# Reload of the saved residual for the second layer norm: DMA split, placement and semaphores

A Trainium2 kernel in raw Bass, reviewed for correctness before it was run.

## The reference

~~~python
import math
import jax, jax.numpy as jnp
from jax import lax
import numpy as np
D_MODEL = 1024
BATCH = 1
SEQ = 512
DEPTH = 1
DEC_BATCH = 8
DEC_SEQ = 16
PAST_LEN = 512
CHUNK = 64
D_CONV = 1024
CONV_W = 3
N_RET_HEADS = 4
RET_DK = 256
RET_DV = 512
D_RET_QK = N_RET_HEADS * RET_DK
D_RET_V = N_RET_HEADS * RET_DV
D_FF = 2816
ROPE_BASE = 10000.0
LN_EPS = 1e-5
GN_EPS = 1e-6
ALPHA = (2 * DEPTH) ** 0.25
BETA = (8 * DEPTH) ** -0.25
SPLITS = (D_CONV, D_CONV, D_CONV, D_RET_QK, D_RET_QK, D_RET_V, D_RET_V, D_MODEL, D_MODEL)
D_IN = sum(SPLITS)
kernel_name = "hybrid_shortconv_retention_macaron_deepnorm_step"
def layer_norm(x, g, b):
    xf = x.astype(jnp.float32)
    mu = xf.mean(-1, keepdims=True)
    var = jnp.square(xf - mu).mean(-1, keepdims=True)
    return ((xf - mu) * lax.rsqrt(var + LN_EPS)).astype(x.dtype) * g + b
def swiglu(x, w_up, w_down):
    a, b = jnp.split(x @ w_up, 2, axis=-1)
    return (jax.nn.silu(a) * b) @ w_down
def rotary(x, pos):
    half = x.shape[-1] // 2
    inv_freq = ROPE_BASE ** (-jnp.arange(half, dtype=jnp.float32) / half)
    ang = pos[:, None] * inv_freq[None, :]
    cos = jnp.cos(ang)[None, :, None, :].astype(x.dtype)
    sin = jnp.sin(ang)[None, :, None, :].astype(x.dtype)
    x1, x2 = x[..., :half], x[..., half:]
    return jnp.concatenate([x1 * cos - x2 * sin, x1 * sin + x2 * cos], axis=-1)
def retention_log_gamma():
    return jnp.log(1.0 - 2.0 ** (-5.0 - jnp.arange(N_RET_HEADS, dtype=jnp.float32)))
def retention_block(q, k, v, S, lg):
    L = q.shape[1]
    idx = jnp.arange(L, dtype=jnp.float32)
    diff = idx[:, None] - idx[None, :]
    decay = jnp.where(diff[None] >= 0,
                      jnp.exp(lg[:, None, None] * jnp.maximum(diff, 0.0)[None]), 0.0)
    scores = jnp.einsum('blhd,bmhd->bhlm', q, k) * decay[None]
    intra = jnp.einsum('bhlm,bmhe->blhe', scores, v)
    cross_dec = jnp.exp(lg[None, :] * (idx[:, None] + 1.0))
    cross = jnp.einsum('blhd,bhde->blhe', q, S) * cross_dec[None, :, :, None]
    k_dec = k * jnp.exp(lg[None, :] * (L - 1.0 - idx[:, None]))[None, :, :, None]
    S_new = jnp.exp(lg * L)[None, :, None, None] * S + jnp.einsum('blhd,blhe->bhde', k_dec, v)
    return intra + cross, S_new
def retention_seq(q, k, v, S0):
    lg = retention_log_gamma()
    B, T, H, _ = q.shape
    if T <= CHUNK:
        return retention_block(q, k, v, S0, lg)
    n = T // CHUNK
    def to_chunks(a):
        return a.reshape(B, n, CHUNK, H, a.shape[-1]).swapaxes(0, 1)
    def step(S, qkv):
        qc, kc, vc = qkv
        o, S = retention_block(qc, kc, vc, S, lg)
        return S, o
    S_fin, o = lax.scan(step, S0, (to_chunks(q), to_chunks(k), to_chunks(v)))
    o = o.swapaxes(0, 1).reshape(B, T, H, o.shape[-1])
    return o, S_fin
def short_conv(u, buf, w):
    T = u.shape[1]
    ext = jnp.concatenate([buf.astype(u.dtype), u], axis=1)
    y = sum(ext[:, j:j + T] * w[j] for j in range(CONV_W))
    return y, ext[:, -(CONV_W - 1):]
def mixer(x, pos, conv_buf, S0, w_in, conv_w, w_conv_br, w_ret_br, w_out):
    B, T, _ = x.shape
    offsets = np.cumsum(SPLITS)[:-1].tolist()
    cb, cc, ch, q, k, v, g, gc, gr = jnp.split(x @ w_in, offsets, axis=-1)
    yc, new_buf = short_conv(cc * ch, conv_buf, conv_w)
    y_conv = (cb * yc) @ w_conv_br
    qh = rotary(q.reshape(B, T, N_RET_HEADS, RET_DK), pos).astype(jnp.float32)
    kh = (rotary(k.reshape(B, T, N_RET_HEADS, RET_DK), pos) * (RET_DK ** -0.5)).astype(jnp.float32)
    vh = v.reshape(B, T, N_RET_HEADS, RET_DV).astype(jnp.float32)
    o, S_new = retention_seq(qh, kh, vh, S0.astype(jnp.float32))
    mu = o.mean(-1, keepdims=True)
    var = jnp.square(o - mu).mean(-1, keepdims=True)
    o = ((o - mu) * lax.rsqrt(var + GN_EPS)).astype(x.dtype).reshape(B, T, D_RET_V)
    y_ret = (o * jax.nn.silu(g)) @ w_ret_br
    m = jax.nn.sigmoid(gc) * y_conv + jax.nn.sigmoid(gr) * y_ret
    return m @ w_out, new_buf, S_new.astype(x.dtype)
def layer(x, pos, conv_buf, S0, ln1_g, ln1_b, ffn1_w_up, ffn1_w_down, w_in, conv_w, w_conv_br,
          w_ret_br, w_out, ln2_g, ln2_b, ffn2_w_up, ffn2_w_down, ln3_g, ln3_b):
    x = layer_norm(ALPHA * x + 0.5 * swiglu(x, ffn1_w_up, ffn1_w_down), ln1_g, ln1_b)
    h, new_buf, S_new = mixer(x, pos, conv_buf, S0, w_in, conv_w, w_conv_br, w_ret_br, w_out)
    x = layer_norm(ALPHA * x + h, ln2_g, ln2_b)
    x = layer_norm(ALPHA * x + 0.5 * swiglu(x, ffn2_w_up, ffn2_w_down), ln3_g, ln3_b)
    return x, new_buf, S_new
def setup_inputs(seed: int = 0) -> dict:
    key = jax.random.key(seed)
    ks = jax.random.split(key, 24)
    f32 = jnp.float32
    def nrm(k, shape, scale):
        return jax.random.normal(k, shape, f32) * scale
    def gain(k):
        return 1.0 + nrm(k, (DEPTH, D_MODEL), 0.02)
    def bias(k):
        return nrm(k, (DEPTH, D_MODEL), 0.02)
    col_scale = jnp.concatenate([
        jnp.full((n,), BETA if i in (2, 5) else 1.0, f32) for i, n in enumerate(SPLITS)])
    return {
        "x_prompt": nrm(ks[0], (BATCH, SEQ, D_MODEL), 1.0),
        "x_sample": nrm(ks[1], (DEC_BATCH, DEC_SEQ, D_MODEL), 1.0),
        "cache_conv": nrm(ks[2], (DEPTH, DEC_BATCH, CONV_W - 1, D_CONV), 1.0),
        "state_ret": nrm(ks[3], (DEPTH, DEC_BATCH, N_RET_HEADS, RET_DK, RET_DV), 1.0),
        "ln1_g": gain(ks[4]),
        "ln1_b": bias(ks[5]),
        "ffn1_w_up": nrm(ks[6], (DEPTH, D_MODEL, 2 * D_FF), D_MODEL ** -0.5),
        "ffn1_w_down": nrm(ks[7], (DEPTH, D_FF, D_MODEL), BETA * D_FF ** -0.5),
        "w_in": nrm(ks[8], (DEPTH, D_MODEL, D_IN), D_MODEL ** -0.5) * col_scale,
        "conv_w": nrm(ks[9], (DEPTH, CONV_W, D_CONV), CONV_W ** -0.5),
        "w_conv_br": nrm(ks[10], (DEPTH, D_CONV, D_MODEL), BETA * D_CONV ** -0.5),
        "w_ret_br": nrm(ks[11], (DEPTH, D_RET_V, D_MODEL), BETA * D_RET_V ** -0.5),
        "w_out": nrm(ks[12], (DEPTH, D_MODEL, D_MODEL), BETA * D_MODEL ** -0.5),
        "ln2_g": gain(ks[13]),
        "ln2_b": bias(ks[14]),
        "ffn2_w_up": nrm(ks[15], (DEPTH, D_MODEL, 2 * D_FF), D_MODEL ** -0.5),
        "ffn2_w_down": nrm(ks[16], (DEPTH, D_FF, D_MODEL), BETA * D_FF ** -0.5),
        "ln3_g": gain(ks[17]),
        "ln3_b": bias(ks[18]),
    }
def reference(x_prompt, x_sample, cache_conv, state_ret, ln1_g, ln1_b, ffn1_w_up, ffn1_w_down,
              w_in, conv_w, w_conv_br, w_ret_br, w_out, ln2_g, ln2_b, ffn2_w_up, ffn2_w_down,
              ln3_g, ln3_b):
    Bp, Tp, _ = x_prompt.shape
    Ts = x_sample.shape[1]
    pos_p = jnp.arange(Tp, dtype=jnp.float32)
    pos_s = PAST_LEN + jnp.arange(Ts, dtype=jnp.float32)
    yp, ys = x_prompt, x_sample
    conv_p, ret_p, conv_s, ret_s = [], [], [], []
    for l in range(DEPTH):
        params = (ln1_g[l], ln1_b[l], ffn1_w_up[l], ffn1_w_down[l], w_in[l], conv_w[l],
                  w_conv_br[l], w_ret_br[l], w_out[l], ln2_g[l], ln2_b[l], ffn2_w_up[l],
                  ffn2_w_down[l], ln3_g[l], ln3_b[l])
        buf0 = jnp.zeros((Bp, CONV_W - 1, D_CONV), x_prompt.dtype)
        S0 = jnp.zeros((Bp, N_RET_HEADS, RET_DK, RET_DV), jnp.float32)
        yp, cbp, sp = layer(yp, pos_p, buf0, S0, *params)
        ys, cbs, ss = layer(ys, pos_s, cache_conv[l], state_ret[l], *params)
        conv_p.append(cbp)
        ret_p.append(sp)
        conv_s.append(cbs)
        ret_s.append(ss)
    conv_prompt = jnp.stack(conv_p)
    ret_prompt = jnp.stack(ret_p)
    conv_sample = jnp.stack(conv_s)
    ret_sample = jnp.stack(ret_s)
    return (yp, ys, conv_prompt, ret_prompt, conv_sample, ret_sample)
_drawn_inputs = setup_inputs
def setup_inputs(seed=0):
    import zlib
    import numpy as np
    out = dict(_drawn_inputs(seed))
    spreads = {}
    factors = {'ln2_g': 2.717, 'ln2_b': 2.836, 'ln3_g': 2.875, 'ln3_b': 2.903}
    for name, (base, spread) in spreads.items():
        noise = np.random.default_rng([zlib.crc32(name.encode()), seed]).standard_normal(out[name].shape)
        drawn = base * np.exp(spread * noise) if base else spread * noise
        out[name] = __import__('jax').numpy.asarray(drawn.astype(out[name].dtype))
    for name, factor in factors.items():
        out[name] = (out[name] * factor).astype(out[name].dtype)
    return out
~~~

## The kernel before

This version passed the check below.

Parts that the change does not touch are left out, as marked.

~~~python
from contextlib import ExitStack
import concourse.bass as bass
import numpy as np
from concourse import mybir
D = 1024
NP, NS_, TS = 512, 8, 16
NT = NP + NS_ * TS
TT = NT // 128
PT = NP // 128
HALF = NT // 2
KT = D // 128
D_FF = 2816
FT = D_FF // 128
PAIRS = 10
GROUPS = (2, 4, 4, 4, 4, 4)
H, DK, DV = 4, 256, 512
PAST_LEN = 512
ALPHA = 2.0 ** 0.25
LN_EPS, GN_EPS = 1e-5, 1e-6
ROPE_BASE = 10000.0
EARLY = 3
FIRST_UNITS = 3
FIRST_HI = 4
IDLE_START, IDLE_TILE, IDLE_UNITS, IDLE_LATE = 24, 16, 16, 16
LEAD = 1
X_PIECES = [(half, range(k, k + 2)) for half in range(2) for k in range(0, KT, 2)]
NSPL = 3
FFN_CHUNKS = 4 + FT
QUADS = 2 * PAIRS
NQRAW = 2
HEAD_CHUNKS = 12
GATE_UNITS = 6
CHUNKS = 2 * FFN_CHUNKS + GATE_UNITS + KT + H * HEAD_CHUNKS + KT
HEAD_BANKS = 72
PROJECTIONS = [(what, j) for j, gates in enumerate((("gc1", "gr1"), ("gc2", "gr2"), ("gc3",), ()))
               for what in ("cc", "ch", "q", "k") + gates + ("cb",)]
QUAD_COUNT = (QUADS, len(PROJECTIONS), QUADS)
QUAD_START = (0, QUADS, QUADS + len(PROJECTIONS))
QUAD_GROUP = (4, len(PROJECTIONS), 4)
PROJ = QUAD_START[1]
PROJ_BANKS = 2 * 4 + 3 * QUADS + 2 * TT * len(GROUPS) + 2 * TT + 2 * 4
HEADS_BANKS = PROJ_BANKS + 3 * len(PROJECTIONS) + 1 + 2 * 2 + 2 * KT
# ... lines 43 to 58 left out
GATES = gates_made(len(PROJECTIONS) - 1) + 2
HT_S, HT_M, HT_Q, HT_K, HT_G, HT_W = 0, 512, 640, 768, 773, 776
# ... lines 61 to 70 left out
SLOT = {A11: 0, S12: 1, A12: 3, S3: 4, A22: 5, S4: 6}
# ... lines 72 to 85 left out
PLACE = [{item: n for n, item in enumerate(operand_order(stage))} for stage in range(3)]
# ... lines 87 to 99 left out
LINK = [{item: n for n, item in enumerate(chain_order(stage))} for stage in range(3)]
# ... lines 101 to 117 left out
def build_layer(nc, a):
    f32, f32r = mybir.dt.float32, mybir.dt.float32r
    ALU, ACT = mybir.AluOpType, mybir.ActivationFunctionType
    ctx = ExitStack()
    with ctx:
        def sb(name, shape, dt=f32):
            return ctx.enter_context(nc.sbuf_tensor(name, shape, dt))
        def sem(name):
            return ctx.enter_context(nc.semaphore(name))
# ... lines 127 to 165 left out
        th, tl = fm.take("th", [128, 4, 4 * HALF], f32r), fm.take("tl", [128, 4, 4 * HALF], f32r)
        t32 = nc.alloc_sbuf_tensor_at("t32", [128, 4, 4 * HALF], f32, offset=fm.at - 4 * 16 * HALF)
        qs = fm.take("quad_s", [128, 4, 512])
        h_at = fm.at
        hh = fm.take("hh", [128, max(GROUPS), NT], f32r)
        hl = fm.take("hl", [128, max(GROUPS), NT], f32r)
        xin = Region(h_at).take("xin", [128, KT, NT])
        ct = [nc.alloc_sbuf_tensor_at(f"ct{n}", [128, 4, NT], f32, offset=at + 4 * HALF)
              for n, at in enumerate((xh_at, xl_at))]
        def quad_tile(n):
            return ct[n][:, :, 0:HALF]
        pm = Region(h_at)
        ccbuf, cy = pm.take("ccbuf", [128, 4, HALF]), pm.take("cy", [128, 4, HALF])
        ctp = [pm.take(f"ctp{n}", [128, 4, HALF]) for n in range(2)]
        def result_tile(q):
            return ccbuf if PROJECTIONS[q][0] == "cc" else ctp[q % 2]
        hm = Region()
        cos, sin = hm.take("cos", [128, NT]), hm.take("sin", [128, NT])
        ht = hm.take("ht", [128, HT_W])
        state = hm.take("state", [128, 4, 2 * DV])
        og_at = hm.at
        qh, ql = hm.take("qh", [128, 2, NT], f32r), hm.take("ql", [128, 2, NT], f32r)
        kh, kl = hm.take("kh", [128, 2, NT], f32r), hm.take("kl", [128, 2, NT], f32r)
        om = Region(og_at)
        ogh, ogl = om.take("ogh", [128, 4, NT], f32r), om.take("ogl", [128, 4, NT], f32r)
        qx = hm.take("qx", [128, 2, 144])
        gate_r = Region(xh_at).take("gate_r", [128, KT, NT])
        mix = Region(xl_at).take("mix", [128, KT, NT])
        vh, vl = hm.take("vh", [128, PT, DV], f32r), hm.take("vl", [128, PT, DV], f32r)
        vs = hm.take("vs", [128, DV])
        on5 = Region(hm.at).take("on5", [128, DV])
        kd = hm.take("kd", [128, 2, DK])
        knh, knl = hm.take("knh", [128, PT, DK], f32r), hm.take("knl", [128, PT, DK], f32r)
        vp, kp = hm.take("vp", [128, 4, DV], f32r), hm.take("kp", [128, 4, DK], f32r)
        km = hm.take("km", [128, 4, DK], f32r)
        SC0 = [0, 512, 896, 1152, 1280]
        rot_at = hm.at
        ogt = Region(hm.at).take("ogt", [128, 1280])
        sc = hm.take("sc", [128, 1424])
        rot = Region(rot_at).take("rot", [128, 2, NT])
        on = Region(hm.at).take("on", [128, 5, DV])
        qkr = Region(hm.at)
        q_raw, k_raw = qkr.take("q_raw", [128, 2, NT]), qkr.take("k_raw", [128, 2, NT])
        sch, scl = hm.take("sch", [128, 1280], f32r), hm.take("scl", [128, 1280], f32r)
        rope = Region(hm.at).take("rope", [128, 2, NT])
        sk = Region(hm.at)
        k4 = [sk.take(n, [128, DK], f32r) for n in ("k4h", "k4l")]
        sv = Region(hm.at + 2 * 4 * NT)
        v4 = [sv.take(n, [128, DV], f32r) for n in ("v4h", "v4l")]
        sg = hm.take("sg", [128, 4, NT])
        sp = hm.take("sp", [128, 2, DV])
        z_kept = Region(sums_at).take("z_kept", [128, TT, D])
        cm = Region(sums_at)
        zh, zl = cm.take("zh", [128, KT, NT], f32r), cm.take("zl", [128, KT, NT], f32r)
        ps = ctx.enter_context(nc.psum_tensor("ps", [128, 8, 512], f32))
        raw_loaded = [sem(f"raw_loaded{i}") for i in range(NSPL)]
        hi_loaded = [sem(f"hi_loaded{i}") for i in range(NSPL)]
        chunk_split = sem("chunk_split")
        first_hi, first_low = sem("first_hi"), sem("first_low")
        quad_loaded = [sem(f"quad_loaded{i}") for i in range(2 * NQRAW)]
        pool_sums, dve_sums = sem("pool_sums"), sem("dve_sums")
        quad_hi, quad_ready = sem("quad_hi"), sem("quad_ready")
        chain_full, chain_copied = sem("chain_full"), sem("chain_copied")
        y_full = sem("y_full")
        c22_made, quad_summed = sem("c22_made"), sem("quad_summed")
        sig_made, h_summed, h_hi = sem("sig_made"), sem("h_summed"), sem("h_hi")
        t_summed, t_hi, t_ready = sem("t_summed"), sem("t_hi"), sem("t_ready")
        chunk_used = sem("chunk_used")
        psum_full, psum_free = sem("psum_full"), sem("psum_free")
        x_in = [sem(f"x_in{n}") for n in range(len(X_PIECES))]
        consts_in, z_in, ln_in, table_in, rope_in, cache_in = (
            sem(n) for n in ("consts_in", "z_in", "ln_in", "table_in", "rope_in", "cache_in"))
        gate_made, gates_saved = sem("gate_made"), sem("gates_saved")
        spilled = [sem(f"spilled{i}") for i in range(2)]
        last_gates_saved, mix_saved = sem("last_gates_saved"), sem("mix_saved")
        gate_c_in = [sem(f"gate_c_in{i}") for i in range(KT // 2)]
        conv_made, conv_hi = sem("conv_made"), sem("conv_hi")
        qk_in = sem("qk_in")
        gate_r_in, mix_in = ([sem(f"{name}{i}") for i in range(KT // 2)] for name in ("gate_r_in", "mix_in"))
        merged_sum, merged_hi, merged_ready = sem("merged_sum"), sem("merged_hi"), sem("merged_ready")
        dve_step = sem("dve_step")
        act_done = sem("act_done")
        x_ready = sem("x_ready")
        h_ready = sem("h_ready")
        plain_summed = sem("plain_summed")
        x_kept, x_low = sem("x_kept"), sem("x_low")
        z_ready = sem("z_ready")
        root_asked = sem("root_asked")
        head_ready = sem("head_ready")
        packed = sem("packed")
        keys_masked = sem("keys_masked")
        conv_ready = sem("conv_ready")
        state_in = [sem(f"state_in{i}") for i in range(4)]
        state_out = [sem(f"state_out{i}") for i in range(4)]
        z_saved, y_out, conv_out, sp_out = sem("z_saved"), sem("y_out"), sem("conv_out"), sem("sp_out")
        ones_made = sem("ones_made")
        block = ctx.enter_context(nc.Block())
        def cols(k, w, of):
            return of[:, k * w:(k + 1) * w]
        def quad_source(n, what):
            if what in (S12, S3, S4):
                return qs[:, 0:2, :] if what == S12 else qs[:, 2 if what == S3 else 3, :]
            r = qraw[:, 2 * (n % NQRAW) + (what != A11), :]
            return r[:, 512:1024] if what == A22 else r[:, 0:512]
        def quad_slot(of, what):
            at = SLOT[what]
            return of[:, at:at + 2, :] if what == S12 else of[:, at, :]
        def by_tile(v):
            return v.rearrange("p m (h c) -> p (m h) c", h=2)
        def tiles_of(v):
            return v[:, :, :].rearrange("p (m h) c -> p m (h c)", h=2)
        def four(v):
            return v.rearrange("p (a b) -> p a b", a=4)
        def pair(b):
            return ps[:, b:b + 2, 0:HALF]
        def two(v):
            return v.rearrange("p (a b) -> p a b", a=2)
        def one(v):
            return v.rearrange("p o k -> p (o k)")
        def gated_parts(n):
            dp, pt = (n // 2, n % 2) if n < 4 else (n - 4, None)
            dvs = slice(2 * dp, 2 * dp + 2)
            if n < 4:
                def part(t):
                    return t[:, dvs, 256 * pt:256 * pt + 256].rearrange("p k (t r) -> p t k r", t=2)
                tmp = ogt[:, 512 * pt:512 * pt + 512].rearrange("p (t k r) -> p t k r", t=2, k=2)
                return part(ogh), part(ogl), tmp, part(sg)
            at = 1024 if n == 4 else 0
            return (ogh[:, dvs, NP:NT], ogl[:, dvs, NP:NT],
                    ogt[:, at:at + 256].rearrange("p (k r) -> p k r", k=2), sg[:, dvs, NP:NT])
        U_V, U_SC, U_G, U_O0, U_OP, U_G2 = 0, 10, 14, 18, 19, 23
        U_O1, U_S1A, U_G3, U_T, U_SP, U_OUT, U_S1B, U_S0 = 25, 26, 30, 32, 38, 40, 44, 64
        SKIPPED = U_S0 - U_S1B - 4 - (2 * KT - 4)
        assert U_S0 + 8 == HEAD_BANKS
        @block.sync
        def _(sync):
            ck, qk = Count(), Count()
            def load(n):
                for _ in range(n):
                    c = ck.at
                    if c >= NSPL:
                        sync.wait_ge(chunk_used, c - NSPL + 1)
                    sync.dma_start(raw[:, c % NSPL, :], a["weights"][c]).then_inc(raw_loaded[c % NSPL], 16)
                    ck.add()
            def load_quad(stage):
                n = qk.at
                if n == QUAD_START[stage] + QUAD_COUNT[stage] + (NQRAW if stage == 0 else 0):
                    return
                for part, what in ((0, S3), (1, A22)):
                    slot = 2 * (n % NQRAW) + part
                    if n >= NQRAW:
                        sync.wait_ge(quad_ready, operand(n - NQRAW, what))
                    sync.dma_start(qraw[:, slot, :], a["quads"][2 * n + part]).then_inc(quad_loaded[slot], 16)
                qk.add()
            def load_x(n):
                half, ks = X_PIECES[n]
                c, f = slice(half * HALF, (half + 1) * HALF), slice(ks[0], ks[-1] + 1)
                sync.dma_start(xin[:, f, c], a["x_T"][:, f, c]).then_inc(x_in[n], 16)
            def ffn(k):
                if k == 0:
                    load_x(0)
                load(1)
                if k == 0:
                    load_x(2)
                    load_x(4)
                    load_x(6)
                load(2)
                if k == 1:
                    sync.wait_ge(merged_ready, KT)
                    for slot in range(4):
                        sync.wait_ge(state_out[slot], 32 * H)
# ... lines 337 to 864 left out
        def _(act):
# ... lines 866 to 903 left out
            def window(ffn):
                x_hi_parts(2 * ffn)
                if ffn == 0:
                    first_hi_part(3)
                    act.dma_start(z[:, 0:PT, :], a["x_prompt"].rearrange("(t p) d -> p t d", p=128)).then_inc(z_in, 16)
                    act.dma_start(z[:, PT, :], a["x_sample"]).then_inc(z_in, 16)
                n = QUAD_START[2 * ffn]
                b = full(2)
# ... lines 912 to 987 left out
            def z_save(t0, t1):
                act.wait_ge(z_ready, t1)
                act.dma_start(a["z_scratch"][:, t0:t1, :], z[:, t0:t1, :]).then_inc(z_saved, 16)
            def roots_and_to_T(saved):
                roots(0, EARLY)
# ... lines 993 to 1047 left out
            def projections():
# ... lines 1049 to 1065 left out
                for m in range(0, KT, 2):
# ... lines 1067 to 1069 left out
                    if m == 0:
# ... lines 1071 to 1074 left out
                        for p in range(2):
                            act.wait_ge(spilled[p], 16 * spills(len(PROJECTIONS), p))
                        qk_load(0)
                        state_load(0, 0)
                        act.dma_start(a["conv_state"], cout[:, :, :, :]).then_inc(conv_out, 16)
            def merge_hi(ms):
                for m in ms:
                    act.wait_ge(merged_sum, m + 1)
                    copy(xh[:, m, :], yr[:, m, :]).then_inc(merged_hi, 1)
            def pack(i, out, parts):
                for n, part in enumerate(parts):
                    for g in range(4):
                        copy(out[32 * n:32 * n + 32, g, :], part[32 * g:32 * g + 32, :].bitcast(f32)
                             ).then_inc(packed, 1)
            def masked_keys(group):
                for bb in range(4):
                    st = 4 * group + bb
                    copy(km[:, bb, :], kp[:, st // 2, :].bitcast(f32),
                         scale=odd_even[:, st % 2:st % 2 + 1]).then_inc(keys_masked, 1)
            def state_store(i, group, slots, use):
                for n, slot in enumerate(slots):
                    act.wait_ge(psum_free, bk(use + 2 * n + 2 - bk.at))
                    act.dma_start(dram_state("ret_sample", group, slot, i),
                                  state[:, slot, :].rearrange("p (k e) -> p k e", k=2)
                                  ).then_inc(state_out[slot], 16)
            def head(i):
                u0 = bk.at
                if i:
                    act.wait_ge(psum_free, bk())
                    table_load(i)
                    for slot in range(4):
                        act.wait_ge(state_out[slot], i * 32)
                    state_load(i, 0)
                bk.add(U_V)
                for t in range(TT):
                    b = full()
                    result(copy(vh[:, t, :] if t < PT else v4[0][:, :], ps[:, b, :]))
                result(copy(vs[:, :], ps[:, b, :]))
                act.wait_ge(table_in, i * 16 + 16)
                for t in range(TT):
                    b = full()
                    if t >= 2:
                        act.wait_ge(psum_free, bk(-2))
                    result(copy(kd[:, t % 2, :], ps[:, b, 0:DK], scale=ht[:, HT_K + t:HT_K + t + 1]))
                act.wait_ge(psum_free, bk())
                pack(i, vp, (v4[0], v4[1], v4[0]))
                pack(i, kp, (k4[0], k4[0], k4[1]))
                act.wait_ge(packed, i * 24 + 24)
                masked_keys(1)
                bk.add(U_G - U_SC)
                def gate(u):
                    b = full(2)
                    result(nc.scalar.activation(two(sg[:, u, :]), pair(b), ACT.Sigmoid))
                gate(0)
                gate(1)
                full()
                state_load(i, 1)
                roots(0, 5)
                bk.add(U_G2 - U_OP)
                gate(2)
                roots(5, 6)
                bk.add(U_G3 - U_O1)
                for half in range(2):
                    act.wait_ge(psum_full, bk(1 + half))
                    result(nc.scalar.activation(cols(half, HALF, sg[:, 3, :]), ps[:, bk.at % 8 + half, 0:HALF],
                                                ACT.Sigmoid))
                bk.add(2)
                state_store(i, 1, (0, 1), u0 + U_S1A)
                for n in range(6):
                    act.wait_ge(psum_free, bk(1))
                    hi, _, tmp, _ = gated_parts(n)
                    result(copy(hi, tmp))
                    bk.add(1)
                act.wait_ge(psum_free, bk(U_OUT - U_SP))
                act.dma_start(a["ret_prompt"][bass.ds(i, 1)].rearrange("o (k p) e -> p (o k) e", p=128),
                              sp[:, :, :]).then_inc(sp_out, 16)
                if i < H - 1:
                    qk_load(i + 1)
                act.wait_ge(psum_full, bk(U_S1B + 4 - U_SP))
                masked_keys(0)
                state_store(i, 1, (2, 3), u0 + U_S1B)
                for slot in range(4):
                    act.wait_ge(state_out[slot], i * 32 + 16)
                state_load(i, 0)
                if i == H - 1:
                    act.dma_start(z_kept[:, :, :], a["z_scratch"]).then_inc(z_in, 16)
                    merge_hi(range(5))
                state_store(i, 0, range(4), u0 + U_S0)
                bk.add(u0 + HEAD_BANKS - bk.at)
            projections()
            for i in range(H):
                head(i)
            merge_hi(range(5, KT))
            act.wait_ge(psum_free, bk())
            ln_load(2)
            act.wait_ge(sp_out, 16 * H)
            bk.add(2 * TT)
            roots_and_to_T(False)
            act.wait_ge(z_ready, 2 * TT)
            ffn(1)
            ln_load(3)
            roots(0, EARLY)
            roots(EARLY, TT)
            for t in range(TT):
                act.wait_ge(z_ready, 2 * TT + t + 1)
                dst = a["y_prompt"][t * 128:(t + 1) * 128, :] if t < PT else a["y_sample"]
                act.dma_start(dst, z[:, t, :]).then_inc(y_out, 16)
            act.wait_ge(y_out, 16 * TT)
            act.wait_ge(conv_out, 16)
            act.wait_ge(sp_out, 16 * H)
            for slot in range(4):
                act.wait_ge(state_out[slot], 32 * H)
        @block.vector
        def _(dve):
            bk, ad, st, hr, zr, root, lo = (Count() for _ in range(7))
            V = nc.vector
            def step(ins):
                st.add()
                ins.then_inc(dve_step, 1)
            def after():
                dve.wait_ge(dve_step, st())
            def full(n=1):
                b = bk.at % 8
                bk.add(n)
                dve.wait_ge(psum_full, bk())
                return b
            def act_result(n=1):
                ad.add(n)
                dve.wait_ge(act_done, ad())
            def tt(out, x, y, op):
                return V.tensor_tensor(out, x, y, op)
            def split(hi, lo, x):
                step(V.tensor_copy(hi, x))
                after()
                return tt(lo, x, hi.bitcast(f32), ALU.subtract)
            def quad_lo_part(n, what):
                lo.add()
                assert lo.at == operand(n, what)
                dve.wait_ge(quad_hi, lo())
                tt(quad_slot(wql, what), quad_source(n, what), quad_slot(wqh, what).bitcast(f32),
                   ALU.subtract).then_inc(quad_ready, 1)
            def second_sum(n):
                dve.wait_ge(pool_sums, 2 * n + 1)
                if n:
                    dve.wait_ge(quad_ready, operand(n - 1, S12))
                tt(qs[:, 1, :], qs[:, 0, :], quad_source(n, A11), ALU.add).then_inc(dve_sums, 1)
            def fourth_sum(n):
                dve.wait_ge(dve_sums, 2 * n + 1)
                if n:
                    dve.wait_ge(quad_ready, operand(n - 1, S4))
                tt(qs[:, 3, :], qs[:, 1, :], quad_source(n, A12), ALU.add).then_inc(dve_sums, 1)
            def x_sums(stage):
                dve.wait_ge(psum_free, bk())
                b11, b12 = xin[:, 0:4, 0:HALF], xin[:, 0:4, HALF:NT]
                b21, b22 = xin[:, 4:8, 0:HALF], xin[:, 4:8, HALF:NT]
                n1, n2, t3, t4 = (four(t32[:, j, :]) for j in range(4))
                t0 = 4 * stage
                tt(n1, b11, b12, ALU.subtract).then_inc(t_summed, 1)
                tt(t3, b22, b12, ALU.subtract).then_inc(t_summed, 1)
                dve.wait_ge(t_summed, t0 + 1)
                V.scalar_tensor_tensor(out=n2, in0=n1, scalar=-1.0, in1=b22, op0=ALU.mult,
                                       op1=ALU.subtract).then_inc(t_summed, 1)
                dve.wait_ge(t_summed, t0 + 3)
                V.scalar_tensor_tensor(out=t4, in0=n2, scalar=-1.0, in1=b21, op0=ALU.mult,
                                       op1=ALU.subtract).then_inc(t_summed, 1)
            def x_lo_parts(stage):
                dve.wait_ge(t_summed, 4 * stage + 4)
                for j, t in enumerate((0, 2, 1, 3)):
                    dve.wait_ge(t_hi, 4 * stage + j + 1)
                    tt(tl[:, t, :], t32[:, t, :], th[:, t, :].bitcast(f32), ALU.subtract).then_inc(t_ready, 1)
            def plain_tile(u):
                act_result()
                b = full(2)
                s = two(sig[:, :])
                tt(s, pair(b), s, ALU.mult).then_inc(psum_free, 2)
                dve.wait_ge(psum_free, bk())
                b = full(2)
                tt(two(h32[:, :]), pair(b), s, ALU.mult).then_inc(psum_free, 2)
# ... lines 1253 to 1394 left out
            def ffn(k):
# ... lines 1396 to 1410 left out
                hr.add(2)
                dve.wait_ge(z_in, 32)
                down(0.5 / ALPHA, 0)
                down(0.5 / ALPHA, 1)
                for g in range(1, len(GROUPS)):
                    for q in range(4):
                        quad(n)
                        n += 1
                    if g < len(GROUPS) - 1:
                        down(0.5 / ALPHA, 0)
                        down(0.5 / ALPHA, 1)
            def down(scale, half, tiles=range(TT), residual=z):
                for t in tiles:
                    b = full()
                    zt = cols(half, 512, z[:, t, :])
                    V.scalar_tensor_tensor(out=zt, in0=ps[:, b, :], scalar=scale, in1=cols(half, 512, residual[:, t, :]),
                                           op0=ALU.mult, op1=ALU.add).then_inc(psum_free, 1)
                dve.wait_ge(psum_free, bk())
# ... lines 1429 to 1446 left out
            def inv_deviation(tiles):
# ... lines 1448 to 1450 left out
                after()
                inv_root(tiles[0], tiles[-1] + 1, LN_EPS / ALPHA ** 2)
            def scale_and_shift(tiles):
                for t in tiles:
# ... lines 1455 to 1459 left out
            def end_stage(k, scale, transpose=True, after_ffn=True):
# ... lines 1461 to 1463 left out
                else:
                    for t in early:
                        down(scale, 0, [t])
                        moments(0, [t])
                residual = z if after_ffn else z_kept
                for t in early:
                    down(scale, 1, [t], residual)
                    moments(1, [t])
                inv_deviation(early)
                dve.wait_ge(ln_in, 32 * k)
                scale_and_shift(early[:2])
                if after_ffn:
                    down(scale, 0, late)
                scale_and_shift(early[2:])
                if transpose:
                    bk.add(len(late))
                    to_T(early)
                    bk.add(-len(late) - 2 * EARLY)
                down(scale, 1, late, residual)
                if transpose:
                    bk.add(2 * EARLY)
# ... lines 1485 to 1519 left out
            ffn(0)
            end_stage(1, 0.5 / ALPHA)
            projections()
            step(V.memset(qx[:, :, 128:144], 0.0))
# ... lines 1524 to 1618 left out
                normalise(b, 5, on5[:, :])
                def new_state(slots, loads):
                    for slot in slots:
                        dve.wait_ge(state_in[slot], i * 48 + 16 * loads)
                        for d in range(2):
                            b = full()
                            s = cols(d, DV, state[:, slot, :])
                            V.scalar_tensor_tensor(out=s, in0=s, scalar=ht[:, HT_G:HT_G + 1], in1=ps[:, b, :],
                                                   op0=ALU.mult, op1=ALU.add).then_inc(psum_free, 1)
                new_state((0, 1), 2)
                for half in range(2):
                    act_result()
                    s, b = cols(half, HALF, sg[:, 3, :]), full()
                    tt(s, ps[:, b, 0:HALF], s, ALU.mult).then_inc(psum_free, 1)
                dve.wait_ge(psum_free, bk())
                gated(0)
                gated(1)
                gated_lo(0)
                after()
                gated(2)
                gated_lo(1)
                after()
                gated(3)
                gated_lo(2)
                gated(4)
                gated_lo(3)
                signal_head()
                gated(5)
                gated_lo(4)
                gated_lo(5)
                signal_head()
                if i:
                    dve.wait_ge(sp_out, i * 16)
                for d in range(2):
                    b = full()
                    V.tensor_copy(sp[:, d, :], ps[:, b, :]).then_inc(psum_free, 1)
                def branch(m, skipped=0):
                    b = full(2)
                    if i:
                        ins = tt(two(yr[:, m, :]), pair(b), two(yr[:, m, :]), ALU.add)
                    else:
                        ins = V.tensor_copy(two(yr[:, m, :]), pair(b))
                    ins.then_inc(psum_free, 2 + skipped)
                    bk.add(skipped)
                    added[m] = bk()
                def merge(m):
                    if m % 2 == 0:
                        dve.wait_ge(gate_r_in[m // 2], 16)
                        dve.wait_ge(mix_in[m // 2], 16)
                    dve.wait_ge(psum_free, added[m])
                    step(tt(yr[:, m, :], yr[:, m, :], gate_r[:, m, :], ALU.mult))
                    after()
                    tt(yr[:, m, :], yr[:, m, :], mix[:, m, :], ALU.add).then_inc(merged_sum, 1)
                def merge_lo(m):
                    dve.wait_ge(merged_hi, m + 1)
                    tt(xl[:, m, :], yr[:, m, :], xh[:, m, :].bitcast(f32), ALU.subtract).then_inc(merged_ready, 1)
                added = {}
                if i == 0:
                    dve.wait_ge(mix_saved, 16 * 4)
                branch(0)
                branch(1)
                new_state((2, 3), 2)
                if i < H - 1:
                    for m in range(2, KT):
                        branch(m, SKIPPED if m == KT - 1 else 0)
                        if m == 4:
                            rotate_query(i + 1)
                    new_state(range(4), 3)
                    return
                for m in range(2, 6):
                    branch(m)
                    merge(m - 2)
                branch(6)
                merge(4)
                branch(KT - 1, SKIPPED)
                merge_lo(0)
                new_state(range(4), 3)
                for m in range(1, 4):
                    merge_lo(m)
                for m in range(5, KT):
                    merge(m)
                    merge_lo(m - 1)
                merge_lo(KT - 1)
            for i in range(H):
                head(i)
            dve.wait_ge(z_in, 48)
            down(1.0 / ALPHA, 0, residual=z_kept)
            end_stage(2, 1.0 / ALPHA, after_ffn=False)
            ffn(1)
            end_stage(3, 0.5 / ALPHA, transpose=False)
def decay_tables():
    f = np.float32
    lg = np.log(f(1.0) - f(2.0) ** (f(-5.0) - np.arange(H, dtype=f))).astype(f)
    k = np.arange(128)
    t = np.zeros((H, 128, HT_W), f)
    scale = f(DK ** -0.5)
    for h in range(H):
        diff = np.arange(NP)[None, :] - k[:, None]
        t[h, :, HT_S:HT_S + NP] = np.where(diff >= 0, np.exp(lg[h] * np.maximum(diff, 0).astype(f)), 0) * scale
        diff = k[None, :] - k[:, None]
        inside = (diff >= 0) & (k[None, :] // TS == k[:, None] // TS)
        t[h, :, HT_M:HT_M + 128] = np.where(inside, np.exp(lg[h] * np.maximum(diff, 0).astype(f)), 0) * scale
        t[h, :, HT_Q:HT_Q + 128] = np.exp(lg[h] * (k % TS + 1).astype(f))[None, :]
        for tile in range(PT):
            t[h, :, HT_K + tile] = np.exp(lg[h] * (NP - 1 - (tile * 128 + k)).astype(f)) * scale
        t[h, :, HT_K + PT] = np.exp(lg[h] * (TS - 1 - k % TS).astype(f)) * scale
        t[h, :, HT_G] = np.exp(lg[h] * f(TS))
    return t
def rope_tables():
    f = np.float32
    half = DK // 2
    inv = (f(ROPE_BASE) ** (-np.arange(half, dtype=f) / f(half))).astype(f)
    pos = np.concatenate([np.arange(NP), np.tile(PAST_LEN + np.arange(TS), NS_)]).astype(f)
    ang = (inv[:, None] * pos[None, :]).astype(f)
    return np.cos(ang).astype(f), np.sin(ang).astype(f)
IN_AT = dict(zip(("cb", "cc", "ch", "q", "k", "v", "g", "gc", "gr"),
                 (int(c) for c in np.cumsum([0, D, D, D, H * DK, H * DK, H * DV, H * DV, D]))))
def quad_chunks(ffn1_up, w_in, ffn2_up):
    out = []
    ffn_columns = [c for p in range(1, PAIRS + 1) for c in (2 * p * 128, 2 * p * 128 + D_FF)]
    columns = [IN_AT[what[0:2]] + 256 * (int(what[2]) if what[0] == "g" else j) for what, j in PROJECTIONS]
    for w, cs in ((ffn1_up, ffn_columns), (w_in, columns), (ffn2_up, ffn_columns)):
        for c in cs:
            for rows in (slice(0, D // 2), slice(D // 2, D)):
                blocks = [w[rows, c + m * 128:c + (m + 1) * 128].reshape(4, 128, 128) for m in range(2)]
                out.append(np.stack(blocks).transpose(2, 0, 1, 3).reshape(128, D))
    return np.stack(out)
def weight_chunks(ffn1_up, ffn1_down, w_in, w_conv, w_ret, w_out, ffn2_up, ffn2_down):
    out = []
    def tiled(w, cols):
        return w.reshape(-1, 128, cols).transpose(1, 0, 2).reshape(128, -1)
    def t_unit(w, c):
        out.append(tiled(w[:, c:c + 128], 128))
    def natural(w, c, k0, k1):
        for k in range(k0, k1, 2):
            out.append(tiled(w[k * 128:(k + 2) * 128, c:c + 512], 512))
    def ffn(up, down):
        f0 = 0
        for tiles in GROUPS:
            for f in range(2 if f0 == 0 else 0):
                t_unit(up, f * 128)
                t_unit(up, D_FF + f * 128)
            if f0 + tiles < FT:
                for half in range(2):
                    natural(down, half * 512, f0, f0 + tiles)
            else:
                for f in (f0, f0 + 2):
                    for half in range(2):
                        natural(down, half * 512, f, f + 2)
            f0 += tiles
    ffn(ffn1_up, ffn1_down)
    for first, units in (("gc", (0, 1)), ("gr", (0, 1, 6, 7))):
        for u in units:
            t_unit(w_in, IN_AT[first] + u * 128)
    for j in range(KT):
        t_unit(w_conv, j * 128)
    for h in range(H):
        natural(w_in, IN_AT["v"] + h * DV, 0, KT)
        for u in range(4):
            t_unit(w_in, IN_AT["g"] + h * DV + u * 128)
        for m in range(4):
            out.append(tiled(w_ret[h * DV:(h + 1) * DV, m * 256:(m + 1) * 256], 256))
    for half in range(2):
        natural(w_out, half * 512, 0, KT)
    ffn(ffn2_up, ffn2_down)
    return np.stack(out)
def kernel(x_prompt, x_sample, cache_conv, state_ret, ln1_g, ln1_b, ffn1_w_up, ffn1_w_down, w_in, conv_w,
           w_conv_br, w_ret_br, w_out, ln2_g, ln2_b, ffn2_w_up, ffn2_w_down, ln3_g, ln3_b):
    import concourse.bacc as bacc
    from concourse.bass_utils import run_bass_kernel_spmd
    def arr(v):
        return np.ascontiguousarray(np.asarray(v))
# ... lines 1791 to 1817 left out
    args = {k[3:]: nc.dram_tensor(k, v.shape, mybir.dt.float32, kind="ExternalInput").ap() for k, v in ins.items()}
    args |= {k: nc.dram_tensor(f"out_{k}", s, mybir.dt.float32, kind="ExternalOutput").ap() for k, s in outs.items()}
    args["z_scratch"] = nc.dram_tensor("z_scratch", (128, TT, D), mybir.dt.float32, kind="Internal").ap()
    for name, shape in (("qk", (H, 2, 128, 2, NT)), ("gate_c", (128, KT, NT)), ("gate_r", (128, KT, NT)),
                        ("mix", (128, KT, NT))):
        args[name] = nc.dram_tensor(f"{name}_scratch", shape, mybir.dt.float32, kind="Internal").ap()
# ... lines 1824 to 1830 left out
~~~

## The change

The residual that the mixer's output is added to is parked in `z_scratch` and brought back into `z_kept` before the second layer norm. The change splits that single reload into one DMA per token tile, each with its own semaphore in `z_kept_in`. It moves the DMAs from the middle of the last head to after the heads on the activation queue, interleaved with the last three `merge_hi` copies. The vector engine then waits only for the tile it is about to add, so it can start on tile 0 while later tiles are still arriving.

~~~diff
--- before.py
+++ after.py
@@ -247,8 +247,9 @@
         act_done = sem("act_done")
         x_ready = sem("x_ready")
         h_ready = sem("h_ready")
         plain_summed = sem("plain_summed")
+        z_kept_in = [sem(f"z_kept_in{t}") for t in range(TT)]
         x_kept, x_low = sem("x_kept"), sem("x_low")
         z_ready = sem("z_ready")
         root_asked = sem("root_asked")
         head_ready = sem("head_ready")
@@ -1156,16 +1157,18 @@
                 for slot in range(4):
                     act.wait_ge(state_out[slot], i * 32 + 16)
                 state_load(i, 0)
                 if i == H - 1:
-                    act.dma_start(z_kept[:, :, :], a["z_scratch"]).then_inc(z_in, 16)
                     merge_hi(range(5))
                 state_store(i, 0, range(4), u0 + U_S0)
                 bk.add(u0 + HEAD_BANKS - bk.at)
             projections()
             for i in range(H):
                 head(i)
-            merge_hi(range(5, KT))
+            for t in range(TT):
+                act.dma_start(z_kept[:, t, :], a["z_scratch"][:, t, :]).then_inc(z_kept_in[t], 16)
+                if 0 < t < KT - 4:
+                    merge_hi([4 + t])
             act.wait_ge(psum_free, bk())
             ln_load(2)
             act.wait_ge(sp_out, 16 * H)
             bk.add(2 * TT)
@@ -1700,10 +1703,11 @@
                     merge_lo(m - 1)
                 merge_lo(KT - 1)
             for i in range(H):
                 head(i)
-            dve.wait_ge(z_in, 48)
-            down(1.0 / ALPHA, 0, residual=z_kept)
+            for t in range(TT):
+                dve.wait_ge(z_kept_in[t], 16)
+                down(1.0 / ALPHA, 0, [t], z_kept)
             end_stage(2, 1.0 / ALPHA, after_ffn=False)
             ffn(1)
             end_stage(3, 0.5 / ALPHA, transpose=False)
 def decay_tables():
~~~

## The check

The check is the build for the chip, then a run in the instruction-level simulator with its race detector on. The run must end, and the outputs must be finite and agree with the reference within bounds. The ways it can end:

A. it passes
B. a data race: two accesses to the same memory (SBUF, PSUM or DRAM) that nothing orders, a PSUM bank conflict among them
C. a semaphore race: a wait that different increments can meet, or an increment or clear that is not ordered with a wait and can change what the wait sees
D. deadlock or hang: instructions wait on each other for ever, whether the build finds the cycle, the simulator stops, or the run times out
E. NaN or inf turns up in an output or on the way
F. wrong values: finite, but they differ from the reference by more than the check allows
G. a read of memory that was never written or still holds another tile's data, or an access out of bounds
H. the build refuses the kernel: no space, an operand or instruction that the hardware rules do not allow, or a check of the builder such as low-precision accumulation
I. the chip stops the program with an error

## The review, before the run

**Who writes and reads `z_kept`.** The only writers shown are the five DMAs `act.dma_start(z_kept[:, t, :], a["z_scratch"][:, t, :])`. The readers are the vector engine's `down(..., 0, [t], z_kept)` and then `down(scale, 1, ..., residual)` inside `end_stage(2, ..., after_ffn=False)`. Each half-0 read of tile t follows `dve.wait_ge(z_kept_in[t], 16)`. All five waits have passed before `end_stage`, so its half-1 reads are covered too.

**Earlier use of the bytes.** `z_kept` lies at `sums_at`, where `zh` and `zl` also lie. The old DMA was issued earlier on the same engine and passed. The new issue point comes after every wait the old one followed, plus those of `state_store(i, 0, range(4), ...)`. Nothing can have used the region between the old issue point and the reads, or the old version would have lost its data. Later users had to follow the vector engine's reads, and those reads now follow each tile's landing.

**`z_scratch` in DRAM.** `z_save` writes it and increments `z_saved`. The wait that protects the reload is in lines not shown. Whatever ordered the old load on the activation engine still precedes the new ones in its program order. The slices `[:, t, :]` are [128, 1024] on both sides, and t runs over 0..4.

**Semaphore counts.** Each `z_kept_in[t]` gets exactly one +16 and one wait for 16. No semaphore is shared between loads in flight. The Trainium skill's "DMA: Bandwidth & Descriptors" warns that a shared one lets partial completions of several DMAs meet a wait, and separate semaphores avoid that. `z_in` now ends at 32, from the prompt and sample loads. The remaining wait shown is `dve.wait_ge(z_in, 32)` in `ffn`, which is satisfied for both k. The `48` wait is gone together with its increment. The semaphores visible come to about 100 with the five new ones, against the 256 on the core, of which some are reserved.

**Coverage of `merge_hi`.** TT is 5 and KT - 4 is 4, so t = 1, 2, 3 give m = 5, 6, 7. With `merge_hi(range(5))` in the last head, all eight are done once and in order, so `merged_hi` still reaches 8.

**Deadlock.**
- The vector engine runs `merge_lo(0)`, which needs only the first `merge_hi`, and then `new_state(range(4), 3)`. That frees the banks the activation engine's last `state_store` waits for.
- It next runs `merge_lo` 1 to 3, then merge(5), `merge_lo(4)`, merge(6), `merge_lo(5)` and so on. The activation engine issues tiles 0 and 1, does `merge_hi` 5, issues tile 2, does 6, issues tile 3, does 7, then issues tile 4.
- Each `merge_hi(m)` needs `merged_sum` m + 1, and the vector engine produces that before asking for `merged_hi` m + 1.
- No reload depends on the mixer's output product or on a `z_kept_in` wait, so there is no cycle.

**PSUM accounting.** `down` per tile adds one to `bk` per call and ends with `dve.wait_ge(psum_free, bk())`. Five calls take the same five units as before, in the same tile order. The extra waits are on the vector engine's own completed instructions. `end_stage` already calls `down(scale, 0, [t])` this way. The arguments `(1.0 / ALPHA, 0, [t], z_kept)` match `down(scale, half, tiles, residual)`.

**Writes to `z`.** They could matter if `z` shares memory with `yr`, whose placement is not shown. The first `full()` waits for an output product that contracts over all eight merged tiles. The vector engine has also waited for each `merge_hi` in `merge_lo`. Neither point is changed.

**Numerics.** Same operands, same operation, same order per element.

**Least trusted place.** A wait for `z_in` at 48 in an omitted section would now never be met. The visible uses give no sign of one, and the only engine that reads `z_kept` is the vector engine, whose wait was replaced.

Chances: A 94%, B 2%, C 0.5%, D 1.5%, E 0.3%, F 0.7%, G 0.5%, H 0.4%, I 0.1%.

Forecast: A

## The result

The version passed the check. It also gave the right result on a Trainium2 chip.

## An earlier try

An earlier version of this change failed with a semaphore race:

~~~text
SemaphoreRace: DVE (I-19340) waits for semaphore $140 z_in >= 48, which can be met by Activation (I-15929) (incremented it to 48) and also by Activation (I-15939) (incremented it to 112): on hardware the wait may pass after either.
~~~

From that version to this one:

~~~diff
--- before.py
+++ after.py
@@ -242,18 +242,19 @@
         conv_made, conv_hi = sem("conv_made"), sem("conv_hi")
         qk_in = sem("qk_in")
         gate_r_in, mix_in = ([sem(f"{name}{i}") for i in range(KT // 2)] for name in ("gate_r_in", "mix_in"))
         merged_sum, merged_hi, merged_ready = sem("merged_sum"), sem("merged_hi"), sem("merged_ready")
         dve_step = sem("dve_step")
         act_done = sem("act_done")
         x_ready = sem("x_ready")
         h_ready = sem("h_ready")
         plain_summed = sem("plain_summed")
+        z_kept_in = [sem(f"z_kept_in{t}") for t in range(TT)]
         x_kept, x_low = sem("x_kept"), sem("x_low")
         z_ready = sem("z_ready")
         root_asked = sem("root_asked")
         head_ready = sem("head_ready")
         packed = sem("packed")
         keys_masked = sem("keys_masked")
         conv_ready = sem("conv_ready")
         state_in = [sem(f"state_in{i}") for i in range(4)]
         state_out = [sem(f"state_out{i}") for i in range(4)]
@@ -1158,19 +1159,19 @@
                 state_load(i, 0)
                 if i == H - 1:
                     merge_hi(range(5))
                 state_store(i, 0, range(4), u0 + U_S0)
                 bk.add(u0 + HEAD_BANKS - bk.at)
             projections()
             for i in range(H):
                 head(i)
             for t in range(TT):
-                act.dma_start(z_kept[:, t, :], a["z_scratch"][:, t, :]).then_inc(z_in, 16)
+                act.dma_start(z_kept[:, t, :], a["z_scratch"][:, t, :]).then_inc(z_kept_in[t], 16)
                 if 0 < t < KT - 4:
                     merge_hi([4 + t])
             act.wait_ge(psum_free, bk())
             ln_load(2)
             act.wait_ge(sp_out, 16 * H)
             bk.add(2 * TT)
             roots_and_to_T(False)
             act.wait_ge(z_ready, 2 * TT)
             ffn(1)
@@ -1698,19 +1699,19 @@
                 for m in range(1, 4):
                     merge_lo(m)
                 for m in range(5, KT):
                     merge(m)
                     merge_lo(m - 1)
                 merge_lo(KT - 1)
             for i in range(H):
                 head(i)
             for t in range(TT):
-                dve.wait_ge(z_in, 32 + 16 * (t + 1))
+                dve.wait_ge(z_kept_in[t], 16)
                 down(1.0 / ALPHA, 0, [t], z_kept)
             end_stage(2, 1.0 / ALPHA, after_ffn=False)
             ffn(1)
             end_stage(3, 0.5 / ALPHA, transpose=False)
 def decay_tables():
     f = np.float32
     lg = np.log(f(1.0) - f(2.0) ** (f(-5.0) - np.arange(H, dtype=f))).astype(f)
     k = np.arange(128)
     t = np.zeros((H, 128, HT_W), f)
~~~

## Which parts matter

Each of these was run through the same check:

- the change without its part at lines 1160 to 1160 (from `act.dma_start(z_kept[:, :, :], a["z_scratch"]).then_inc(z_in, 16)`) of the kernel before: failed with a data race ("RaceCondition: Single-core race (core 0) / WRITE(z_kept_109) without proper synchronization with prior op WRITE(z_kept_109) that updates z_in to 48, but this WRITE only waited on z_in >= 32. Both are SDMA packets (numbered per (queue, engine) ring, over the whole run, in the order their producers registered them): prior is packets on HWDGE queue of Activation (qActDynamicHW) engines 0,1,2,3,4,5,6,7,8,9,10,11,12,13,14,15 (#113 on engine 0); current is packets on HWDGE queue of Activation (qActDynamicHW) engines 0,1,2,3,4,5,6,7,8,9,10,11,12,13,14,15 (#118 ")
- the change without its part at lines 1167 to 1167 (from `merge_hi(range(5, KT))`) of the kernel before: deadlocked ("DeadlockException: Deadlock detected! / simulate(): machine quiescent with 52 timeline(s) still parked — deadlock: /   core 0 I-10917: parked on DeviceAcquire { device: Engine { engine: PE, component: WAIT_STAGE }, role: OTHER, parts: DeviceParts { mask: 65535, mode: 0 } }")
- the change without its part at lines 1704 to 1705 (from `dve.wait_ge(z_in, 48)`) of the kernel before: deadlocked ("DeadlockException: Deadlock detected! / simulate(): machine quiescent with 52 timeline(s) still parked — deadlock: /   core 0 I-10917: parked on DeviceAcquire { device: Engine { engine: PE, component: WAIT_STAGE }, role: OTHER, parts: DeviceParts { mask: 65535, mode: 0 } }")

## Why

**The loads and the vector engine's adds.** Each tile's load carries its own semaphore, `.then_inc(z_kept_in[t], 16)`. The vector engine executes `dve.wait_ge(z_kept_in[t], 16)` before `down(1.0 / ALPHA, 0, [t], z_kept)`. One increment and one wait exist per semaphore, so only the load of tile t can meet the wait for tile t. All five waits precede `end_stage(2, ...)`, so its half-1 reads of `z_kept` are covered as well.

**The small slip that breaks it.** The earlier try differs only in the semaphore. All five loads added 16 to `z_in`, and the vector engine waited for `32 + 16 * (t + 1)`. The race report says that `z_in >= 48` could be met by I-15929, which brought it to 48, and also by I-15939, which brought it to 112.

The values name the trips. From 32, five steps of 16 give 48, 64, 80, 96 and 112, so these are the loads of t = 0 and t = 4. The numbering agrees: five DMAs plus three wait-and-copy pairs put the last load ten instructions after the first.

A DMA's semaphore climbs as its engines finish. Other loads can therefore fill the count before tile 0 has fully landed, as the Trainium skill's "DMA: Bandwidth & Descriptors" describes for transfers in flight on one semaphore. Waiting for the whole sum, as `dve.wait_ge(z_in, 32)` does for its two loads, lacks that weakness because nothing else in the printed code now adds to `z_in`.

**One writer of `z_kept`.** The old full load had to go. With it kept beside the new ones, the run failed with a write-write race on `z_kept`. The earlier load takes `z_in` to 48, while the later write had only waited on `z_in >= 32`. Both were on Activation's hardware queue, and the detector did not accept that as order.

**Both ends of the new handshake.** Two runs deadlocked, each leaving out one end.
- With the old `merge_hi(range(5, KT))` kept, no load increments `z_kept_in`. The vector engine's wait, the first statement after its heads, then has no producer anywhere in the code.
- With the old `dve.wait_ge(z_in, 48)` kept, the old load is gone and the visible increments stop `z_in` at 32.

Both messages name a PE instruction, I-10917, and no semaphore. Being stopped before the first `down` of this stage fits both, but the unmet vector wait is read from the code.

**The `merge_hi` copies.** `if 0 < t < KT - 4` with TT = 5 and KT = 8 gives t = 1, 2, 3, so `merge_hi([4 + t])` covers 5, 6 and 7. Together with `merge_hi(range(5))` this makes eight in order. A bound of `KT - 5` would drop m = 7 and leave the vector engine's `merge_lo(KT - 1)` waiting for a `merged_hi` of 8 (not run).

**PSUM counts.** Five calls of `down` on one tile advance `bk` by the same five banks in the same order as one call over all tiles. Each call ends in `dve.wait_ge(psum_free, bk())`, which concerns the vector engine's own finished reads.

**What is not settled.** The wait that orders `z_scratch`'s write before its reload lies in omitted lines, and no run varied it. The pass says it holds. The same goes for the last users of the bytes at `sums_at`, which `zh` and `zl` share. No speed figure is shown.

## On a chip

This version gave the right result on a Trainium2 chip, so nothing is left open for that run. No chip run of the earlier try is shown; that stale tiles could be read there rests on the skill page about DMA completion counts, which reports stale reads on trn2 for in-flight loads sharing a semaphore.

## The review in hindsight

The forecast of A was right. The deciding step was "Each `z_kept_in[t]` gets exactly one +16 and one wait for 16. No semaphore is shared between loads in flight." The race in the earlier try turns on exactly that point, and the review named the hazard that separate semaphores avoid.

The review also followed `z_in` down to 32 and noted that "The `48` wait is gone together with its increment". The run that kept the old wait deadlocked, which supports that accounting. The t = 1, 2, 3 count for `merge_hi` and the check of the deadlock order were worked with numbers and stand.

Its least trusted place, an omitted wait for `z_in` at 48, is closed by the pass. It did not remark that the old load had to be removed to avoid two unordered writes of `z_kept`; that is an omission of little weight, since the diff removes it.

## What to carry to other kernels

When one DMA is split so that a consumer can start on the first piece, give each piece its own semaphore. Stepped thresholds on a shared one can be met by another piece's increments, even when all pieces are issued in order from one engine. A wait for the full sum of a fixed set of loads does not have this weakness, provided that nothing else adds to the semaphore before the wait has passed. Remove the old load, its increment and its wait together: here the kept load raced with the new ones, and leaving out either end of the new handshake deadlocked.
